# A change to a kernel

A Trainium2 kernel in raw Bass. Each change is traced through the code before it is run; then its result is given, and at the end why.

## The inputs

From the reference program:

~~~python
D_MODEL = 1024
BATCH = 1
SEQ = 512
DEPTH = 1
DEC_BATCH = 1
DEC_SEQ = 512
PAST_LEN = 128
GRID_W = 64
HA = 4
DK_A = 128
DV_A = 128
CONV_K = 5
CHUNK = 64
HB = 8
DH_B = 64
WIN_ROWS = 8
WIN_COLS = 16
N_EXPERTS = 16
EC_FACTOR = 2
D_EXPERT = 2048
RMS_EPS = 1e-6
N_MOD = 6
A_QKV_W = HA * DK_A * 2 + HA * DV_A
A_Z_W = HA * DV_A
A_W = HA * DV_A
B_W = HB * DH_B
IN_WIDTHS = (A_QKV_W, A_Z_W, 2 * HA, 2 * HA, B_W, B_W, B_W, D_MODEL, D_MODEL)
IN_WIDTH = sum(IN_WIDTHS)
kernel_name = "hybrid_deltanet_natten_ec_moe_encoder"
_drawn_inputs = setup_inputs
def setup_inputs(seed: int = 0) -> dict:
    key = jax.random.key(seed)
    ks = jax.random.split(key, 24)
    nrm = lambda k, shp, s: jax.random.normal(k, shp, jnp.float32) * s
    dt = jnp.exp(jax.random.uniform(ks[10], (DEPTH, 2, HA), jnp.float32,
                                    minval=float(np.log(1e-3)), maxval=float(np.log(1e-1))))
    return {
        "x_prompt": nrm(ks[0], (BATCH, SEQ, D_MODEL), 1.0),
        "x_sample": nrm(ks[1], (DEC_BATCH, DEC_SEQ, D_MODEL), 1.0),
        "c_prompt": nrm(ks[2], (BATCH, D_MODEL), 1.0),
        "c_sample": nrm(ks[3], (DEC_BATCH, D_MODEL), 1.0),
        "w_ada": nrm(ks[4], (DEPTH, D_MODEL, N_MOD * D_MODEL), D_MODEL ** -0.5),
        "b_ada": nrm(ks[5], (DEPTH, N_MOD * D_MODEL), 0.02),
        "norm1_g": 1.0 + nrm(ks[6], (DEPTH, D_MODEL), 0.02),
        "w_in": nrm(ks[7], (DEPTH, D_MODEL, IN_WIDTH), D_MODEL ** -0.5),
        "conv_w": nrm(ks[8], (DEPTH, CONV_K, A_QKV_W), CONV_K ** -0.5),
        "a_log": jnp.log(jax.random.uniform(ks[9], (DEPTH, 2, HA), jnp.float32, minval=1.0, maxval=16.0)),
        "dt_bias": dt + jnp.log(-jnp.expm1(-dt)),
        "gn_w": 1.0 + nrm(ks[11], (DEPTH, DV_A), 0.02),
        "rpb": nrm(ks[12], (DEPTH, HB, 2 * WIN_ROWS - 1, 2 * WIN_COLS - 1), 0.02),
        "w_oa": nrm(ks[13], (DEPTH, A_W, D_MODEL), A_W ** -0.5),
        "w_ob": nrm(ks[14], (DEPTH, B_W, D_MODEL), B_W ** -0.5),
        "w_out": nrm(ks[15], (DEPTH, D_MODEL, D_MODEL), D_MODEL ** -0.5),
        "norm2_g": 1.0 + nrm(ks[16], (DEPTH, D_MODEL), 0.02),
        "w_router": nrm(ks[17], (DEPTH, D_MODEL, N_EXPERTS), D_MODEL ** -0.5),
        "w_gate": nrm(ks[18], (DEPTH, N_EXPERTS, D_MODEL, D_EXPERT), D_MODEL ** -0.5),
        "w_up": nrm(ks[19], (DEPTH, N_EXPERTS, D_MODEL, D_EXPERT), D_MODEL ** -0.5),
        "w_down": nrm(ks[20], (DEPTH, N_EXPERTS, D_EXPERT, D_MODEL), D_EXPERT ** -0.5),
        "final_g": 1.0 + nrm(ks[21], (D_MODEL,), 0.02),
    }
def setup_inputs(seed=0):
    import zlib
    import numpy as np
    out = dict(_drawn_inputs(seed))
    spreads = {}
    factors = {'norm1_g': 3.298, 'gn_w': 4.468, 'rpb': 7.283, 'norm2_g': 2.814, 'final_g': 2.756}
    for name, (base, spread) in spreads.items():
        noise = np.random.default_rng([zlib.crc32(name.encode()), seed]).standard_normal(out[name].shape)
        drawn = base * np.exp(spread * noise) if base else spread * noise
        out[name] = __import__('jax').numpy.asarray(drawn.astype(out[name].dtype))
    for name, factor in factors.items():
        out[name] = (out[name] * factor).astype(out[name].dtype)
    return out
~~~

## The kernel

This version passes the check below. Parts that the changes do not touch are left out, as marked.

~~~python
from contextlib import ExitStack
import concourse.bass as bass
from concourse import mybir
F32 = mybir.dt.float32
F32R = mybir.dt.float32r
U32 = mybir.dt.uint32
ALU = mybir.AluOpType
ACT = mybir.ActivationFunctionType
AX_X = mybir.AxisListType.X
P = 128
D_MODEL = 1024
SEQ = 512
GROUPS = 2
TOK = GROUPS * SEQ
KD = D_MODEL // P
TPG = SEQ // P
# ... lines 17 to 23 left out
NCHUNK = SEQ // CHUNK
HB = 8
DH = 64
# ... lines 27 to 37 left out
OFF_QB = OFF_SMALL + 4 * HA
OFF_GA = OFF_QB + 3 * HB * DH
# ... lines 40 to 43 left out
EARLY_TILES = (3 * HB * DH + 2 * D_MODEL) // P
GATE_TILE = 3 * HB * DH // P
# ... lines 46 to 62 left out
    def __init__(self, eng, sem, before=0):
        self.eng, self.sem, self.before, self.n = eng, sem, before, 0
# ... lines 65 to 78 left out
    for sem in sems:
        eng.sem_inc(sem, 1)
def shared_buffers(nc, ctx):
    def sb(name, shape, dt=F32):
        return ctx.enter_context(nc.sbuf_tensor(name, shape, dt))
# ... lines 84 to 93 left out
def first_buffers(nc, ctx, m):
    def sb(name, shape):
        return ctx.enter_context(nc.sbuf_tensor(name, shape, F32))
    def sem(name):
        return ctx.enter_context(nc.semaphore(name))
    first = {"levelmask": sb("levelmask", [P, 2, LEVELS, CHUNK]), "posmask": sb("posmask", [P, 2, CHUNK]),
             "uptoc": sb("uptoc", [P, 2, CHUNK]), "identc": sb("identc", [P, CHUNK]),
             "cqkv": sb("cqkv", [P, 2, 3, SEQ])}
# ... lines 102 to 118 left out
    first["wg_in"] = [sem(f"wg_in{i}") for i in range(2)]
# ... lines 120 to 123 left out
PROJ_TILES = A_TILES + GATE_TILE
# ... lines 125 to 141 left out
def phase_front(nc, a, m, ps, conv_dram, early_dram, mod_dram, first):
    NU = PROJ_TILES * GROUPS
# ... lines 144 to 150 left out
    with ExitStack() as ctx:
        def sb(name, shape, dt=F32):
            return ctx.enter_context(nc.sbuf_tensor(name, shape, dt))
        sems = []
        def sem(name):
            sems.append(nc.alloc_semaphore(name))
            return sems[-1]
        hT, hh, hl, tab = m["hT"], m["hh"], m["hl"], m["tab"]
# ... lines 159 to 259 left out
        with nc.Block() as block:
            @block.sync
            def _(sp):
# ... lines 263 to 347 left out
            def _(pool):
# ... lines 349 to 431 left out
            def _(pe):
# ... lines 433 to 533 left out
            def _(act):
# ... lines 535 to 554 left out
                def split(tile):
                    act.wait_ge(w_in[tile % 4], 16 * (tile // 4 + 1))
                    if tile >= 3:
                        act.wait_ge(proj_ps, GROUPS * (tile - 2))
                    act.activation(whi[tile % 3][:, :, :], wraw[tile % 4], ACT.Copy).then_inc(whi_done, 1)
# ... lines 560 to 637 left out
            def _(dve):
# ... lines 639 to 663 left out
                def split(tile):
                    dve.wait_ge(whi_done, tile + 1)
                    if tile == 0:
                        dve.wait_ge(ada_ps, 4)
                    dve.tensor_tensor(wlo[tile % 3][:, :, :], wraw[tile % 4], whi[tile % 3][:, :, :].bitcast(F32), ALU.subtract).then_inc(wlo_done, 1)
# ... lines 669 to 687 left out
                def decay(part):
# ... lines 689 to 707 left out
                    elif part == 3:
# ... lines 709 to 713 left out
                        dve.tensor_tensor(rest[:, :, :], ps[:, 7, 192:256].rearrange("p (t h) -> p t h", t=NT),
                                          tab[:, CUM, :, :], ALU.subtract).then_inc(cum_sb, 1)
# ... lines 716 to 737 left out
                split(0)
# ... lines 739 to 756 left out
                split(1)
                split(2)
                for u in range(NU):
                    if u in n_conv:
                        convolve(u)
                    if u % GROUPS == 1 and u // GROUPS + 3 < PROJ_TILES:
                        split(u // GROUPS + 3)
# ... lines 764 to 779 left out
def load_pair(eng, early_dram, first, h):
    v = early_dram[0:GATE_TILE * P, :].rearrange("(b h p) (g t) -> b h p g t", p=P, b=3, g=GROUPS)
    eng.dma_start(first["qT"][h % 2], v[0, h]).then_inc(first["qk_in"][h % 2], 16)
    eng.dma_start(first["kT"][h % 2], v[1, h]).then_inc(first["qk_in"][h % 2], 16)
def load_v(eng, early_dram, first, h):
    v = early_dram[0:GATE_TILE * P, :].rearrange("(b h p) (g t) -> b h p g t", p=P, b=3, g=GROUPS)
    src = v[2, h]
    for g in range(GROUPS):
# ... lines 788 to 796 stand in the diff
    NC1 = NCHUNK - 1
    SPLIT = NCHUNK // 2
# ... lines 799 to 803 left out
    with ExitStack() as ctx:
        def sb(name, shape, dt=F32):
            return ctx.enter_context(nc.sbuf_tensor(name, shape, dt))
        sems = []
        def sem(name):
            sems.append(nc.alloc_semaphore(name))
# ... lines 810 to 824 stand in the diff
        xb = sb("xb", [P, 2, TPG, CHUNK])
        xT = sb("xTd", [P, 2, TPG, CHUNK])
# ... lines 827 to 847 left out
        gram_ps = sem("gram_ps")
# ... lines 849 to 851 left out
        qeT_ps = sem("qeT_ps")
# ... lines 853 to 860 left out
        kd_done = sem("kd_done")
# ... lines 862 to 868 left out
        u_sb = [sem(f"u_sb{d}") for d in range(2)]
# ... lines 870 to 878 left out
        ro_done = sem("ro_done")
# ... lines 880 to 885 stand in the diff
            return c // 2, HALVES[c % 2]
# ... lines 887 to 898 left out
        with nc.Block() as block:
            @block.sync
            def _(sp):
                load_gate(sp, a, first, 0)
                for n in range(2, NU):
# ... lines 904 to 907 left out
                for i in range(4):
# ... lines 909 to 914 stand in the diff
                def times(dst, src, quantity, n, d):
                    return pool.tensor_tensor(dst[:, :, :], src[:, :, :], bcast(tab[:, quantity, tiles(n), head(n, d)], 2, P), ALU.mult)
                def make_kd(n):
                    pool.wait_ge(kn_done, n + 1)
                    for d in range(2):
                        if n >= 1:
                            pool.wait_ge(kv_ps[d], n * NC1)
                        times(kd[d], kn, EREST, n, d).then_inc(kd_done, 1)
# ... lines 923 to 928 left out
                def make_qe(n):
                    pool.wait_ge(qn_done, n + 1)
                    if n >= 1:
                        pool.wait_ge(qeT_ps, 2 * n)
                    for d in range(2):
                        times(qe[d], qn, ECUM, n, d).then_inc(qe_done, 1)
                def make_kbe(n):
                    pool.wait_ge(kn_done, n + 1)
                    for d in range(2):
                        if n >= 1:
                            pool.wait_ge(w_ps, n)
                        times(kbe[d], kn, BECUM, n, d).then_inc(kbe_done, 1)
                def make_inv0(n, d):
# ... lines 942 to 947 left out
                    pool.tensor_tensor(inv[:, d, :, :], bcast(identc[:, :], 1, TPG), inv[:, d, :, :],
                                       ALU.subtract).then_inc(inv0_done, 1)
# ... lines 950 to 959 left out
                for n in range(NU):
                    if n + 1 < NU:
# ... lines 962 to 965 left out
                    if n + 1 < NU:
# ... lines 967 to 970 left out
                make_ro(NU - 1)
            @block.tensor
            def _(pe):
# ... lines 974 to 994 left out
                def out_turn(n):
                    pe.wait_ge(on_done, n + 1)
                    pe.wait_ge(kn_done, min(n + 3, NU))
# ... lines 998 to 1012 left out
                def channels(n, i):
                    if n >= 1:
                        pe.wait_ge(u_sb[i], n)
                    pe.wait_ge((kn_done, qn_done)[i], n + 1)
                    turn(i, (kn, qn)[i], chn_ps)
                def gram(n, i):
# ... lines 1019 to 1024 left out
                    for t in range(TPG):
                        for half in HALVES:
                            mm = pe.matmul(ps[half, (4, 3)[i], t * CHUNK:(t + 1) * CHUNK], (knT, qnT)[i][:, t, half], knT[:, t, half],
                                           start=True, stop=True)
                    mm.then_inc(gram_ps, 1)
# ... lines 1030 to 1086 left out
                def upd(n, lv):
                    pe.wait_ge(y_sb, n * LV + lv + 1)
                    pe.wait_ge(invT_sb, n * LV + lv + 1)
                    if lv < LV - 1:
                        for t2 in range(TPG // 2):
                            for d in range(2):
                                for h in range(2):
                                    for tp in ((0, 1), (1, 0))[h]:
                                        src = HALVES[tp]
                                        slot = 2 * t2 + h
                                        lo = d * P + t2 * CHUNK
                                        mm = pe.matmul(ps[HALVES[h], tp, lo:lo + CHUNK], invT[src, d, slot, :], xb[src, d, slot, :],
# ... lines 1099 to 1126 left out
                def scan_ws(n, i):
                    for d in range(2):
                        t, half = place(chunks(d)[i])
                        pe.wait_ge(state_done[d], n * NC1 + i)
# ... lines 1131 to 1134 left out
                def scan_kv(n, i):
                    for d in range(2):
                        if i == 0:
                            pe.wait_ge(kd_done, 2 * n + 2)
                            pe.wait_ge(u_sb[d], n + 1)
                        else:
                            pe.wait_ge(vnew_done[d], n * NC1 + i)
                    if i < NC1:
# ... lines 1143 to 1150 left out
                def out_states(n, tiles, begin):
                    if begin:
                        pe.wait_ge(qk_done, min(n + 2, NU))
# ... lines 1154 to 1162 left out
                def out_chunks(n, tiles):
                    pe.wait_ge(vnew_done[0], (n + 1) * NC1)
                    pe.wait_ge(vnew_done[1], (n + 1) * NC1)
                    for t in tiles:
                        for d in range(2):
                            for half in HALVES:
# ... lines 1169 to 1174 stand in the diff
                channels(0, 0)
                channels(0, 1)
# ... lines 1177 to 1181 left out
                for n in range(NU):
                    more = n + 1 < NU
                    for lv in range(LV):
                        y(n, lv)
                        inv_turn(n, lv)
                        if n >= 1:
                            if SPLIT + lv < NCHUNK:
                                scan_ws(n - 1, SPLIT + lv)
# ... lines 1190 to 1196 left out
                        if n >= 1:
                            if SPLIT + lv < NC1:
                                scan_kv(n - 1, SPLIT + lv)
# ... lines 1200 to 1205 left out
                        if lv == 2 and more:
                            rows(n + 1)
                        if lv == 4 and more:
# ... lines 1209 to 1212 left out
                    if more:
                        channels(n + 1, 0)
# ... lines 1215 to 1220 stand in the diff
                    if n >= 1:
                        out_turn(n - 1)
# ... lines 1223 to 1233 stand in the diff
                        tok_v(n + 1)
# ... lines 1235 to 1245 stand in the diff
                def decay(n):
                    act.wait_ge(diff_done, 2 * TPG * (n + 1))
                    act.activation(both(dec[:, :, :, :]), both(dec[:, :, :, :]), ACT.Exp, scale=-1.0).then_inc(dec_done, 1)
                def channels(n, i):
                    act.wait_ge(chn_ps, 2 * n + i + 1)
                    if n >= 1:
                        act.wait_ge(gram_ps, 2 * n)
                    act.activation((knT, qnT)[i][:, :, :], ps[:, i, :], ACT.Copy).then_inc(chn_sb, 1)
                def qe_turned(n, d):
                    act.wait_ge(qeT_ps, 2 * n + d + 1)
                    if n >= 2:
                        act.wait_ge(o_ps, n - 1)
                    act.activation(qeT[n % 2][d][:, :, :], ps[:, 4 + d, :], ACT.Copy).then_inc(qeT_sb, 1)
                def x_turned(n):
# ... lines 1260 to 1262 left out
                    act.activation(both(xT[:, :, :, :]), ps[:, 3, :], ACT.Copy).then_inc(xturn_sb, 1)
                def qk_turned(n):
# ... lines 1265 to 1267 left out
                    act.activation(both(qkT[n % 2][:, :, :, :]), ps[:, 2, :], ACT.Copy).then_inc(qkT_sb, 1)
                def inverse_turned(n, lv):
# ... lines 1270 to 1272 left out
                    if lv < LV - 1:
                        for d in range(2):
                            ins = act.activation(slots(invT, d, 0), crossed(4, 5, d), ACT.Copy)
                        ins.then_inc(invT_sb, 1)
                    else:
                        act.activation(invT[:, :, :, :], pair(4, 5), ACT.Copy).then_inc(invT_sb, 1)
# ... lines 1279 to 1286 left out
                def make_vb(n, d):
# ... lines 1288 to 1290 left out
                    for t in range(TPG):
                        tt = n % GROUPS * TPG + t
                        ins = act.activation(vb[d][:, t, :], ps[:, 2, t * P:(t + 1) * P], ACT.Copy,
# ... lines 1294 to 1301 left out
                for n in range(NU):
                    more = n + 1 < NU
                    make_vb(n, 0)
                    for lv in range(LV):
                        inverse_turned(n, lv)
                        if lv == 0:
                            make_vb(n, 1)
                        if lv == 1:
# ... lines 1310 to 1315 stand in the diff
                        for i in range(4):
                            act.wait_ge(first["out_kept"][i], 16 * GROUPS * PROJ_TILES // 4)
                    act.wait_ge(w_ps, n + 1)
                    for i in range(2):
                        act.activation(wT[:, :, :, i, :].rearrange("p d t c -> p (d t) c"),
                                       ps[:, 4 + i, :].rearrange("p (k c) -> p k c", c=CHUNK), ACT.Copy).then_inc(w_sb, 1)
                    if more:
                        channels(n + 1, 0)
                        channels(n + 1, 1)
# ... lines 1325 to 1331 stand in the diff
                    h = n // GROUPS
                    dve.tensor_tensor(dst[:, :, :], ps[:, src, :].rearrange("p (t c) -> p t c", t=TPG),
                                      bcast(rqk[:, h, b, tiles(n)], 2, P), ALU.mult).then_inc(done, 1)
                def make_kn(n):
                    dve.wait_ge(tokk_ps, n + 1)
                    if n >= 1:
                        dve.wait_ge(kd_done, 2 * n)
                        dve.wait_ge(kbe_done, 2 * n)
                        dve.wait_ge(chn_ps, 2 * n)
                    normalize(kn, 1, 2, n, kn_done)
                def make_qn(n):
# ... lines 1343 to 1346 left out
                    normalize(qn, 0, 3, n, qn_done)
                def differences(n, d):
# ... lines 1349 to 1351 left out
                    for t in range(TPG):
                        tt = n % GROUPS * TPG + t
                        lo = d * HW + t * CHUNK
                        dve.scalar_tensor_tensor(out=dec[:, d, t, :], in0=ps[:, 5 if n == 0 else 2, lo:lo + CHUNK],
                                                 scalar=tab[:, CUM, tt, head(n, d):head(n, d) + 1], in1=posmask[:, d, :],
                                                 op0=ALU.subtract, op1=ALU.add).then_inc(diff_done, 1)
                def make_x(n, d):
                    dve.wait_ge(gram_ps, 2 * n + 1)
# ... lines 1360 to 1368 left out
                def make_qk(n):
                    dve.wait_ge(gram_ps, 2 * n + 2)
# ... lines 1371 to 1385 left out
                def gated_out(n):
                    h, g = divmod(n, GROUPS)
# ... lines 1388 to 1392 left out
                def scan_vnew(n, i):
                    for d in range(2):
                        t, half = place(chunks(d)[i])
                        dve.wait_ge(ws_ps[d], n * NC1 + i)
                        dve.tensor_tensor(vnew[d][half, t, :], vnew[d][half, t, :], ps[half, 6 + d, 0:P],
                                          ALU.subtract).then_inc(vnew_done[d], 1)
                def scan_state(n, i):
                    for d in range(2):
                        c = chunks(d)[i]
                        dve.wait_ge(kv_ps[d], n * NC1 + i + 1)
# ... lines 1403 to 1423 left out
                def inverse(n, lv):
                    dve.wait_ge(upd_ps, n * LV + lv + 1)
                    if lv < LV - 1:
                        for d in range(2):
                            ins = dve.tensor_tensor(slots(inv, d, 1), slots(inv, d, 1), crossed(0, 1, d), ALU.subtract)
                        ins.then_inc(inv_done, 1)
                    else:
                        dve.tensor_tensor(invT[:, :, :, :], invT[:, :, :, :], pair(0, 1), ALU.subtract).then_inc(inv_done, 1)
# ... lines 1432 to 1437 left out
                for n in range(NU):
                    more = n + 1 < NU
                    for lv in range(LV):
                        i = SPLIT + lv
# ... lines 1442 to 1444 left out
                        if lv == 4 and more:
                            differences(n + 1, 1)
                        inverse(n, lv)
                        if n >= 1 and i < NC1:
# ... lines 1449 to 1451 left out
                        if lv == 3 and more:
# ... lines 1453 to 1458 stand in the diff
                    for d in range(2):
# ... lines 1460 to 1462 left out
                        dve.tensor_copy(vnew[d][:, :, :].rearrange("p t c -> p (t c)"), ps[:, d, :]).then_inc(u_sb[d], 1)
# ... lines 1464 to 1470 left out
                    if more:
# ... lines 1472 to 1474 left out
                    if more:
# ... lines 1476 to 1481 left out
                for i in range(SPLIT, NCHUNK):
                    scan_vnew(NU - 1, i)
                    if i < NC1:
                        scan_state(NU - 1, i)
                mean_square(NU - 1)
                normed_out(NU - 1)
                gated_out(NU - 1)
        nc.clear_and_free_semaphores(sems)
        nc.all_engine_barrier()
def phase_attention(nc, a, m, ps, early_dram, first, late):
    NW = PAIRS * GROUPS * 2 * TPG
    PER_PAIR = NW // PAIRS
    GTILES = 2 * KD
    GUNITS = GTILES * GROUPS
    TERMS = 3 * KD
    PER_SLOT = GUNITS * TERMS // NW
# ... lines 1498 to 1500 left out
    SET = 4
    hh, hl = m["hh"], m["hl"]
    rel, outside = first["rel"], first["outside"]
    with ExitStack() as ctx:
        def sb(name, shape, dt=F32):
            return ctx.enter_context(nc.sbuf_tensor(name, shape, dt))
        def sem(name):
            return ctx.enter_context(nc.semaphore(name))
# ... lines 1509 to 1520 left out
        wg = first["wg"]
        sb("same_offset_g", [P, 94])
        ghi = [sb(f"ghi{i}", [P, KD, P], F32R) for i in range(2)]
        glo = [sb(f"glo{i}", [P, KD, P], F32R) for i in range(2)]
        gates_out = sb("gates_out", [P, GROUPS, SEQ])
        gst = [gates_out[:, g, :] for g in range(GROUPS)]
        wg_in = first["wg_in"]
        ghi_done = sem("ghi_done")
        glo_done = sem("glo_done")
        gate_ps = sem("gate_ps")
        gate_sb = sem("gate_sb")
        gate_out = [sem(f"gate_out{g}") for g in range(GROUPS)]
# ... lines 1533 to 1547 left out
        def unit(w):
            h, r = divmod(w, PER_PAIR)
            g, r = divmod(r, 2 * TPG)
            t, hp = divmod(r, 2)
# ... lines 1552 to 1556 left out
        NSET = NW // SET
# ... lines 1558 to 1567 left out
            lo = w % SET // 2 * 2 * P
            return ps[:, bank + w % 2, lo:lo + 2 * P]
# ... lines 1570 to 1579 stand in the diff
                        sp.wait_ge(vt_ps, GROUPS * h)
                        load_v(sp, early_dram, first, h)
# ... lines 1582 to 1588 stand in the diff
            @block.gpsimd
            def _(pool):
# ... lines 1591 to 1594 left out
                for h in range(PAIRS):
                    for hp in range(2):
                        if h >= 1:
                            pool.wait_ge(sc_done, PER_PAIR * h - (1 - hp))
                        for kind, (x0, x1) in enumerate(KINDS):
# ... lines 1600 to 1602 left out
                            pool.tensor_tensor(bias[:, hp, at].rearrange("p (x r) -> p x r", r=8),
                                               src.rearrange("p (x r) -> p x r", r=RPB_R)[:, :, 0:8],
                                               outside[:, at].rearrange("p (x r) -> p x r", r=8),
                                               ALU.subtract).then_inc(bias_done, 1)
# ... lines 1607 to 1622 stand in the diff
                        if r == TERMS - 1:
                            mm.then_inc(gate_ps, 1)
# ... lines 1625 to 1650 left out
                def values(pair):
                    h, g, _, t = unit(2 * pair)
# ... lines 1653 to 1662 left out
                for s in range(NSET + 2):
                    if s < NSET:
# ... lines 1665 to 1670 left out
                        turn_v(h, g)
                    if 1 <= s < NSET + 1:
# ... lines 1673 to 1695 stand in the diff
                    act.wait_ge(pT_ps, (v // SET + 1) * SET)
                    if v >= SET:
                        act.wait_ge(pv_ps, v // SET * (SET // 2))
                    act.activation(pT[:, v % SET, :], at(v, 4), ACT.Copy).then_inc(pT_sb, 1)
                def expose(w):
# ... lines 1701 to 1704 left out
                    if w >= 2 * SET:
                        act.wait_ge(rden_done, w - 2 * SET + 1)
# ... lines 1707 to 1717 stand in the diff
                            act.wait_ge(pv_ps, PER_HEADS * (h - 1) + (g + 1) * TPG)
                        act.activation(vtok[0:CHUNK, g, 0, :], ps[0:CHUNK, 6 + g, 0:P], ACT.Copy)
                        act.activation(vtok[CHUNK:P, g, TPG, :], ps[CHUNK:P, 6 + g, 0:P], ACT.Copy)
                        act.activation(vtok[:, g, 1:TPG, :], ps[:, 6 + g, P:], ACT.Copy).then_inc(vtok_sb, 1)
                    if s >= 1:
                        for v in range(SET * (s - 1), SET * s):
                            keep_probs(v)
# ... lines 1725 to 1739 stand in the diff
                    n = width(t)
                    if g == 0 and t == 0:
# ... lines 1742 to 1746 left out
                    dve.tensor_tensor(sc[:, w % SET, 0:n], at(w, 2)[:, 0:n], bias[:, hp, b0:b0 + n],
                                      ALU.subtract).then_inc(sc_done, 1)
                    dve.wait_ge(sc_done, w + 1)
                    dve.tensor_reduce(low[:, w % SET:w % SET + 1], sc[:, w % SET, 0:n], AX_X, ALU.min).then_inc(low_done, 1)
                def scale(v):
# ... lines 1752 to 1755 left out
                    if v >= 2 * SET:
                        dve.wait_ge(scaled, v - 2 * SET + 1)
# ... lines 1758 to 1764 stand in the diff
                            biased(w)
                        for w in range(SET * s, SET * (s + 1)):
                            scale(w)
                    if s in OUT_AT:
                        h, g = OUT_AT[s]
                        dve.wait_ge(pv_ps, PER_HEADS * h + (g + 1) * TPG)
# ... lines 1771 to 1778 stand in the diff
HALF = KD * FW // 2
TURNS = [("u", 0), ("g", 1), ("u", 1), ("d", 0), ("g", 2), ("u", 2), ("d", 1), ("g", 3), ("u", 3), ("d", 2), ("g", 0), ("d", 3)]
TURNS_LAST = TURNS[:10] + TURNS[11:]
RAW_SLOTS = 8
def load_half(eng, a, raw, raw_in, e, kind, n, half, slot, ahead=0):
# ... lines 1784 to 1790 left out
    eng.dma_start(raw[slot].rearrange("p (k n) -> p k n", k=k), src.rearrange("p e k n -> p (e k) n")).then_inc(raw_in[slot], 16)
def load_widen(eng, a, late, j):
    raw, got = late["wj_raw"][j % 2], late["wj_in"][j % 2]
    col = slice(j * P, (j + 1) * P)
    eng.dma_start(raw[:, 0:HA, :], a["w_oa"].rearrange("a (k p) n -> p (a k) n", p=P)[:, :, col]).then_inc(got, 16)
    eng.dma_start(raw[:, HA:KD, :], a["w_ob"].rearrange("a (k p) n -> p (a k) n", p=P)[:, :, col]).then_inc(got, 16)
def load_merge_gate(eng, early_dram, late, job):
    j, g = divmod(job, GROUPS)
    gates_v = early_dram[GATE_TILE * P:, :].rearrange("(b j p) t -> p b j t", p=P, b=2)
    eng.dma_start(late["graw"][job % 3][:, :, :], gates_v[:, :, j, g * SEQ:(g + 1) * SEQ]).then_inc(late["graw_in"][job % 3], 16)
def late_buffers(nc, outer, m):
    late = {"graw_in": [outer.enter_context(nc.semaphore(f"graw_in{i}")) for i in range(3)],
            "wj_in": [outer.enter_context(nc.semaphore(f"wj_in{i}")) for i in range(2)]}
    with ExitStack() as ctx:
        def sb(name, shape, dt=F32):
            return ctx.enter_context(nc.sbuf_tensor(name, shape, dt))
        late["graw"] = [sb(f"graw{i}", [P, 2, SEQ]) for i in range(3)]
        wj_raw1 = sb("wj_raw1", [P, KD, P])
        with ExitStack() as after:
            def sb2(name, shape):
                return after.enter_context(nc.sbuf_tensor(name, shape, F32))
            late["mul2row"] = sb2("mul2row", [P, GROUPS, D_MODEL])
            late["shift2"] = sb2("shift2", [P, GROUPS, D_MODEL])
            late["xm"] = sb2("xm", [P, 2, D_MODEL])
            late["h2"] = sb2("h2", [P, 2, D_MODEL])
# ... lines 1816 to 1824 left out
def phase_out(nc, a, m, ps, late, early_dram, mod_dram, x2_dram, h2_dram, raw, raw_in, split):
# ... lines 1826 to 1834 left out
    a_hi, a_lo, wout_hi, wout_lo = (split[n] for n in ("a_hi", "a_lo", "wout_hi", "wout_lo"))
    with ExitStack() as ctx:
        def sb(name, shape, dt=F32):
            return ctx.enter_context(nc.sbuf_tensor(name, shape, dt))
        def sem(name):
            return ctx.enter_context(nc.semaphore(name))
# ... lines 1841 to 1853 left out
        first = sb("first_token", [PARTS * NR, 1])
# ... lines 1855 to 1910 left out
        with nc.Block() as block:
            @block.sync
            def _(sp):
# ... lines 1914 to 1976 left out
            def _(pool):
# ... lines 1978 to 2007 left out
            def _(pe):
# ... lines 2009 to 2077 left out
            def _(act):
# ... lines 2079 to 2129 left out
            def _(dve):
# ... lines 2131 to 2230 left out
                st.did(dve.tensor_copy(m["gates"][:, :], ps[:, 1, 0:NE]))
                st.did(dve.tensor_copy(m["token"][:, 0:NE], ps[:, 1, NE:2 * NE]))
                st.settle()
def phase_experts(nc, a, m, ps, x2_dram, h2_dram, raw, raw_in, y):
    NH = 2 * len(TURNS)
    PART_SLOTS, AHEAD = 6, 4
    FIRST = 2
    at = {turn: 2 * i for i, turn in enumerate(TURNS)}
    with ExitStack() as ctx:
        def sb(name, shape, dt=F32):
            return ctx.enter_context(nc.sbuf_tensor(name, shape, dt))
        def sem(name):
            return ctx.enter_context(nc.semaphore(name))
# ... lines 2244 to 2302 left out
        with nc.Block() as block:
            @block.sync
            def _(sp):
# ... lines 2306 to 2326 left out
            def _(pool):
# ... lines 2328 to 2343 left out
                    pool.tensor_copy(gate[:, :], m["gates"][:, bass.ds(e, 1)]).then_inc(gate_ready, 1)
# ... lines 2345 to 2365 left out
            def _(pe):
# ... lines 2367 to 2393 left out
                def body(e, last):
# ... lines 2395 to 2402 left out
                    for x in range(2 * len(turns(last))):
                        kind, n, half = piece(last, x)
                        slot = (FIRST + x) % PART_SLOTS
# ... lines 2406 to 2444 left out
            def _(act):
# ... lines 2446 to 2456 left out
                def high(e, x):
                    slot = (FIRST + x) % RAW_SLOTS
# ... lines 2459 to 2472 left out
                def body(e, last):
                    count = 2 * len(turns(last))
# ... lines 2475 to 2504 left out
            def _(dve):
# ... lines 2506 to 2521 left out
                def low(e, x):
                    slot = (FIRST + x) % PART_SLOTS
# ... lines 2524 to 2532 left out
                def body(e, last):
                    count = 2 * len(turns(last))
# ... lines 2535 to 2575 left out
def build(nc, a, y):
# ... lines 2577 to 2580 left out
    early_dram = nc.dram_tensor("early_dram", (EARLY_TILES * P, TOK), F32).ap()
    with ExitStack() as outer:
        ps = outer.enter_context(nc.psum_tensor("ps", [P, 8, 512], F32))
# ... lines 2584 to 2588 left out
        with ExitStack() as alias:
            split = {name: alias.enter_context(nc.sbuf_tensor(name, [P, KD, TOK], F32R)) for name in ("wout_hi", "a_lo")}
# ... lines 2591 to 2595 left out
        with ExitStack() as ctx:
            m.update(shared_buffers(nc, ctx))
            first = first_buffers(nc, ctx, m)
            with ExitStack() as early:
                early.enter_context(nc.sbuf_tensor("kept_for_h_high", [P, KD * TOK], F32))
                m["xt"] = early.enter_context(nc.sbuf_tensor("xt", [P, NT, D_MODEL], F32))
                early.enter_context(nc.sbuf_tensor("kept_for_out", [P, 4, SEQ], F32))
                m["ada_early"] = early.enter_context(nc.sbuf_tensor("ada_early", [P, 3, 4 * ADA_BLOCK], F32))
            m["hh"], m["hl"] = [ctx.enter_context(nc.sbuf_tensor(name, [P, KD, TOK], F32R)) for name in ("h_high", "h_low")]
# ... lines 2605 to 2608 left out
        with ExitStack() as ctx:
            for name in ("graw", "wj_raw"):
                ctx.enter_context(nc.sbuf_tensor(f"kept_{name}", [P, 3 if name == "graw" else 1, TOK], F32))
            split["a_hi"] = ctx.enter_context(nc.sbuf_tensor("a_hi", [P, KD, TOK], F32R))
            split["wout_lo"] = ctx.enter_context(nc.sbuf_tensor("wout_lo", [P, KD, D_MODEL], F32R))
# ... lines 2614 to 2635 left out
~~~

## The check

Each version is built for the chip and then run in the instruction-level simulator with its race detector on. The run must end, and the outputs must be finite and agree with the reference within bounds. A version can fail by a data race, a semaphore race, a deadlock, NaN or inf, wrong values, a read of memory that it has not written, or a refusal by the build. The simulator fills memory that was never written with NaN and refuses most reads of bytes that still belong to an earlier tile. The race detector takes semaphore waits and drains, with what follows from them, as order. Queue order serves between TensorE's matmuls and transposes, except in the row-tile case below; on another engine it does not order a compute instruction's write after an earlier compute instruction's read, whatever the distance. It also counts as data races, when nothing orders them, two engines on one PSUM bank and 32-partition quadrant, reads included; two matmuls from different row tiles of one tiling mode into one bank and quadrant; and two Pool instructions in which different Q7 cores both read or both write the same 16 partitions, the cores being counted from each operand's start partition. A wait on an engine's compute instruction covers its earlier compute instructions. Most reads of SBUF or PSUM bytes last written under another tensor's name are refused, padding included.

## Change 1, to the kernel above

~~~diff
--- before.py
+++ after.py
@@ -788,9 +788,12 @@
         ends = src[:, g, :].rearrange("p (b c) -> p b c", c=CHUNK)[:, 0:NCHUNK:NCHUNK - 1, :]
         eng.dma_start(first["vT"][:, g, 0:P].rearrange("p (b c) -> p b c", c=CHUNK), ends).then_inc(first["v_in"], 16)
     eng.dma_start(first["vT"][:, :, P:], src[:, :, CHUNK:SEQ - CHUNK]).then_inc(first["v_in"], 16)
+def gate_slot(tile):
+    return (0, 1) if tile == 0 else ((tile - 1) % 2, (tile - 1) // 2 + (2 if tile % 2 else 1))
 def load_gate(eng, a, first, tile):
     w = a["w_in"].rearrange("a (k p) n -> p (a k) n", p=P)
-    eng.dma_start(first["wg"][tile % 2], w[:, :, OFF_GA + tile * P:OFF_GA + (tile + 1) * P]).then_inc(first["wg_in"][tile % 2], 16)
+    slot = gate_slot(tile)[0]
+    eng.dma_start(first["wg"][slot], w[:, :, OFF_GA + tile * P:OFF_GA + (tile + 1) * P]).then_inc(first["wg_in"][slot], 16)
 def phase_deltanet(nc, a, m, ps, conv_dram, early_dram, first):
     NU = HA * GROUPS
     LV = LEVELS - 1
@@ -810,15 +813,18 @@
             return sems[-1]
         vnew = [sb(f"vnew{d}", [P, TPG, P]) for d in range(2)]
         wT = sb("wT", [P, 2, TPG, 2, CHUNK])
-        qn = sb("qn", [P, TPG, P])
-        kn = sb("kn", [P, TPG, P])
-        qnT = sb("qnT", [P, TPG, P])
-        knT = sb("knT", [P, TPG, P])
+        with ExitStack() as spent:
+            def sb2(name):
+                return spent.enter_context(nc.sbuf_tensor(name, [P, TPG, P], F32))
+            qn, kn, qnT, knT, qe0, qe1 = [sb2(name) for name in ("qn", "kn", "qnT", "knT", "qe0", "qe1")]
+        qe = [qe0, qe1]
+        gd_hi = sb("gd_hi", [P, KD, P], F32R)
+        gd_lo = sb("gd_lo", [P, KD, P], F32R)
+        gd_out = sb("gd_out", [P, GROUPS, SEQ])
         vb = [sb(f"vb{d}", [P, TPG, P]) for d in range(2)]
         spare = m["obT"][:, :, :].rearrange("p h t -> p (h t)")
         kbe = [spare[:, d * SEQ:(d + 1) * SEQ].rearrange("p (t c) -> p t c", t=TPG) for d in range(2)]
         kd = [spare[:, (2 + d) * SEQ:(3 + d) * SEQ].rearrange("p (t c) -> p t c", t=TPG) for d in range(2)]
-        qe = [sb(f"qe{d}", [P, TPG, P]) for d in range(2)]
         qeT = [[sb(f"qeT{i}{d}", [P, TPG, P]) for d in range(2)] for i in range(2)]
         gsum = [sb(f"gsum{d}", [P, TPG, CHUNK]) for d in range(2)]
         dec = sb("dec", [P, 2, TPG, CHUNK])
@@ -880,6 +886,11 @@
         on_done = sem("on_done")
         oT_ps = sem("oT_ps")
         oa_done = sem("oa_done")
+        gdhi_done = sem("gdhi_done")
+        gdlo_done = sem("gdlo_done")
+        gd_ps = sem("gd_ps")
+        gd_sb = sem("gd_sb")
+        gd_kept = sem("gd_kept")
         def chunks(d):
             return range(NCHUNK) if d == 0 else range(NCHUNK - 1, -1, -1)
         def place(c):
@@ -909,6 +920,8 @@
                     sp.wait_ge(first["out_kept"][i], 16 * GROUPS * PROJ_TILES // 4)
                 sp.wait_ge(tokv_ps, NU)
                 load_pair(sp, early_dram, first, 0)
+                sp.wait_ge(gdlo_done, 1)
+                load_gate(sp, a, first, 1)
                 load_v(sp, early_dram, first, 0)
             @block.gpsimd
             def _(pool):
@@ -1169,6 +1182,20 @@
                                 mm = pe.matmul(ps[half, 3, t * P:(t + 1) * P], qkT[n % 2][half, d, t, :], vnew[d][half, t, :],
                                                start=False, stop=d == 1, skip_group_check=True)
                     return mm
+                products = iter(range(GROUPS * 3 * KD))
+                def gates(count):
+                    for _ in range(count):
+                        g, r = divmod(next(products), 3 * KD)
+                        k, term = divmod(r, 3)
+                        if g == 0 and r == 0:
+                            pe.wait_ge(gdlo_done, 1)
+                            pe.wait_ge(u_sb[0], NU)
+                            pe.wait_ge(u_sb[1], NU)
+                        w = (gd_hi, gd_hi, gd_lo)[term][:, k, :]
+                        x = (m["hh"], m["hl"], m["hh"])[term][:, k, g * SEQ:(g + 1) * SEQ]
+                        mm = pe.matmul(ps[:, g, :], w, x, start=(r == 0), stop=(r == 3 * KD - 1))
+                        if r == 3 * KD - 1:
+                            mm.then_inc(gd_ps, 1)
                 tok_k(0)
                 tok_q(0)
                 rows(0)
@@ -1215,6 +1242,8 @@
                     scan_ws(n, 1)
                     if more:
                         gram(n + 1, 0)
+                    else:
+                        gates(3)
                     scan_kv(n, 1)
                     if more:
                         tok_q(n + 1)
@@ -1223,11 +1252,19 @@
                     scan_ws(n, 2)
                     if more:
                         channels(n + 1, 1)
+                    else:
+                        gates(3)
                     scan_kv(n, 2)
+                    if not more:
+                        gates(2)
                     scan_ws(n, 3)
                     if more:
                         x_turn(n + 1)
+                    else:
+                        gates(3)
                     scan_kv(n, 3)
+                    if not more:
+                        gates(2)
                     if more:
                         qe_turn(n + 1, 0)
                         qe_turn(n + 1, 1)
@@ -1235,11 +1272,15 @@
                 for i in range(SPLIT, NCHUNK):
                     scan_ws(NU - 1, i)
                     if i < NC1:
+                        gates(3)
                         scan_kv(NU - 1, i)
+                        gates(2)
                 out_states(NU - 1, (1, 2), True)
                 out_states(NU - 1, (0, 3), False)
                 out_chunks(NU - 1, (1, 2))
                 out_chunks(NU - 1, (0, 3)).then_inc(o_ps, 1)
+                gates(GROUPS * 3 * KD - 3 * 3 - 2 * 2 - (NC1 - SPLIT) * 5)
+                assert not list(products)
                 out_turn(NU - 1)
             @block.scalar
             def _(act):
@@ -1310,6 +1351,11 @@
                             qk_turned(n)
                     if more:
                         decay(n + 1)
+                    else:
+                        act.wait_ge(kd_done, 2 * NU)
+                        act.wait_ge(gram_ps, 2 * NU)
+                        act.wait_ge(first["wg_in"][0], 16)
+                        act.activation(gd_hi[:, :, :], first["wg"][0], ACT.Copy).then_inc(gdhi_done, 1)
                     if n >= 1:
                         squares(n - 1)
                     if n == 0:
@@ -1325,7 +1371,18 @@
                         x_turned(n + 1)
                         qe_turned(n + 1, 0)
                         qe_turned(n + 1, 1)
+                gates_v = early_dram[GATE_TILE * P:, :].rearrange("(j p) t -> j p t", p=P)
+                def keep_gate(g):
+                    act.wait_ge(gd_ps, g + 1)
+                    if g == 0:
+                        act.wait_ge(qeT_ps, 2 * NU)
+                    act.activation(gd_out[:, g, :], ps[:, g, :], ACT.Copy).then_inc(gd_sb, 1)
+                    act.wait_ge(gd_sb, g + 1)
+                    act.dma_start(gates_v[0][:, g * SEQ:(g + 1) * SEQ], gd_out[:, g, :]).then_inc(gd_kept, 16)
+                keep_gate(0)
                 squares(NU - 1)
+                keep_gate(1)
+                act.wait_ge(gd_kept, 32)
             @block.vector
             def _(dve):
                 def normalize(dst, b, src, n, done):
@@ -1453,6 +1510,9 @@
                             differences(n + 1, 0)
                     if more:
                         make_kn(n + 1)
+                    else:
+                        dve.wait_ge(gdhi_done, 1)
+                        dve.tensor_tensor(gd_lo[:, :, :], first["wg"][0], gd_hi[:, :, :].bitcast(F32), ALU.subtract).then_inc(gdlo_done, 1)
                     if n == 0:
                         for i in range(4):
                             dve.wait_ge(first["out_kept"][i], 16 * GROUPS * PROJ_TILES // 4)
@@ -1570,10 +1630,10 @@
         with nc.Block() as block:
             @block.sync
             def _(sp):
-                load_gate(sp, a, first, 1)
+                load_gate(sp, a, first, 2)
                 load_pair(sp, early_dram, first, 1)
-                for tile in range(2, GTILES):
-                    sp.wait_ge(glo_done, tile - 1)
+                for tile in range(3, GTILES):
+                    sp.wait_ge(glo_done, tile - 2)
                     load_gate(sp, a, first, tile)
                     h = tile // 4 + 1
                     if tile % 4 == 2 and h < PAIRS:
@@ -1582,7 +1642,7 @@
                     if tile % 4 == 1 and 2 <= h < PAIRS:
                         sp.wait_ge(s_ps, PER_PAIR * (h - 1))
                         load_pair(sp, early_dram, first, h)
-                sp.wait_ge(gate_out[0], 16 * (KD + 1))
+                sp.wait_ge(gate_out[0], 16 * KD)
                 load_merge_gate(sp, early_dram, late, 0)
                 sp.wait_ge(glo_done, GTILES - 1)
                 load_widen(sp, a, late, 0)
@@ -1607,16 +1667,16 @@
             @block.tensor
             def _(pe):
                 ident = m["ident"][:, :]
-                products = iter(range(GUNITS * TERMS))
+                products = iter(range(GROUPS * TERMS, GUNITS * TERMS))
                 def gates(count):
                     for _ in range(count):
                         u, r = divmod(next(products), TERMS)
                         k, term = divmod(r, 3)
                         tile, g = divmod(u, GROUPS)
                         if r == 0:
-                            pe.wait_ge(glo_done, tile + 1)
-                            if u >= 2:
-                                pe.wait_ge(gate_sb, u - 1)
+                            pe.wait_ge(glo_done, tile)
+                            if tile >= 2:
+                                pe.wait_ge(gate_sb, u - 1 - GROUPS)
                         w = (ghi, ghi, glo)[term][tile % 2][:, k, :]
                         x = (hh, hl, hh)[term][:, k, g * SEQ:(g + 1) * SEQ]
                         mm = pe.matmul(ps[:, u % 2, :], w, x, start=(r == 0), stop=(r == TERMS - 1))
@@ -1673,23 +1733,24 @@
                         for w in range(SET * (s - 1), SET * s):
                             turn(w)
                     if s < NSET:
-                        gates(2 * TERMS)
+                        gates((GTILES - 1) * GROUPS * TERMS // NSET)
                 assert not list(products)
             @block.scalar
             def _(act):
                 gates_v = early_dram[GATE_TILE * P:, :].rearrange("(j p) t -> j p t", p=P)
                 def split(tile):
-                    act.wait_ge(wg_in[tile % 2], 16 * (tile // 2 + 1))
-                    if tile >= 2:
-                        act.wait_ge(gate_ps, GROUPS * (tile - 1))
-                    act.activation(ghi[tile % 2][:, :, :], wg[tile % 2][:, :, :], ACT.Copy).then_inc(ghi_done, 1)
+                    slot, loads = gate_slot(tile)
+                    act.wait_ge(wg_in[slot], 16 * loads)
+                    if tile >= 3:
+                        act.wait_ge(gate_ps, GROUPS * (tile - 2))
+                    act.activation(ghi[tile % 2][:, :, :], wg[slot][:, :, :], ACT.Copy).then_inc(ghi_done, 1)
                 def keep_gate(u):
                     tile, g = divmod(u, GROUPS)
-                    act.wait_ge(gate_ps, u + 1)
-                    if tile >= 1:
-                        act.wait_ge(gate_out[g], 16 * tile)
+                    act.wait_ge(gate_ps, u + 1 - GROUPS)
+                    if tile >= 2:
+                        act.wait_ge(gate_out[g], 16 * (tile - 1))
                     act.activation(gst[g], ps[:, u % 2, :], ACT.Copy).then_inc(gate_sb, 1)
-                    act.wait_ge(gate_sb, u + 1)
+                    act.wait_ge(gate_sb, u + 1 - GROUPS)
                     act.dma_start(gates_v[tile][:, g * SEQ:(g + 1) * SEQ], gst[g]).then_inc(gate_out[g], 16)
                 def keep_probs(v):
                     h, g, hp, t = unit(v)
@@ -1707,11 +1768,8 @@
                     act.activation(pr[:, w % SET, 0:width(t)], sc[:, w % SET, 0:width(t)], ACT.Exp, scale=-1.0,
                                    bias=low[:, w % SET:w % SET + 1],
                                    accum_out=den[:, w % (2 * SET):w % (2 * SET) + 1]).then_inc(exp_done, 1)
-                split(0)
+                split(1)
                 for s in range(NSET + 1):
-                    if s >= 1:
-                        keep_gate(2 * s - 2)
-                        keep_gate(2 * s - 1)
                     for h, g in V_AT.get(s, ()):
                         act.wait_ge(vt_ps, GROUPS * h + g + 1)
                         if h >= 1:
@@ -1725,15 +1783,18 @@
                     if s < NSET:
                         for w in range(SET * s, SET * (s + 1)):
                             expose(w)
-                        if s + 1 < GTILES:
-                            split(s + 1)
+                        if s >= 1:
+                            keep_gate(2 * s)
+                            keep_gate(2 * s + 1)
+                        if s + 2 < GTILES:
+                            split(s + 2)
                 for g in range(GROUPS):
-                    act.wait_ge(gate_out[g], 16 * GTILES)
+                    act.wait_ge(gate_out[g], 16 * (GTILES - 1))
             @block.vector
             def _(dve):
                 def split(tile):
-                    dve.wait_ge(ghi_done, tile + 1)
-                    dve.tensor_tensor(glo[tile % 2][:, :, :], wg[tile % 2][:, :, :], ghi[tile % 2][:, :, :].bitcast(F32),
+                    dve.wait_ge(ghi_done, tile)
+                    dve.tensor_tensor(glo[tile % 2][:, :, :], wg[gate_slot(tile)[0]][:, :, :], ghi[tile % 2][:, :, :].bitcast(F32),
                                       ALU.subtract).then_inc(glo_done, 1)
                 def biased(w):
                     h, g, hp, t = unit(w)
@@ -1758,7 +1819,7 @@
                     dve.reciprocal(rden[:, at8], den[:, at8]).then_inc(rden_done, 1)
                     dve.wait_ge(rden_done, v + 1)
                     dve.tensor_scalar(pr[:, v % SET, 0:n], pr[:, v % SET, 0:n], rden[:, at8], None, ALU.mult).then_inc(scaled, 1)
-                split(0)
+                split(1)
                 for s in range(NSET + 2):
                     if s < NSET:
                         for w in range(SET * s, SET * (s + 1)):
@@ -1771,8 +1832,8 @@
                         dst = m["obT"][:, h, g * SEQ:(g + 1) * SEQ]
                         dve.tensor_copy(dst.rearrange("p (r c) -> p r c", r=ROWS),
                                         ps[:, 6 + g, :].rearrange("p (c r) -> p r c", r=ROWS)).then_inc(ob_done, 1)
-                    if s < NSET and s + 1 < GTILES:
-                        split(s + 1)
+                    if s < NSET and s + 2 < GTILES:
+                        split(s + 2)
 QUARTERS = 4
 FW = D_EXPERT // QUARTERS
 FT = FW // P
~~~

### Trace

1. Diff in order.
 - `gate_slot`/`load_gate`: tile to slot and load count for `wg`, `wg_in`.
 - Deltanet buffers: `qn..qe1` move into a closed stack; `gd_hi`, `gd_lo`, `gd_out` follow at the same addresses.
 - Five new semaphores `gdhi_done`, `gdlo_done`, `gd_ps`, `gd_sb`, `gd_kept`.
 - Deltanet SP: waits `gdlo_done`, then loads gate tile 1, before `load_v(0)`.
 - Deltanet PE: `gates` into banks 0 and 1, spread over the tail of unit NU-1.
 - Deltanet ACT: `gd_hi` copy, `keep_gate(0)`, `keep_gate(1)`, final wait.
 - Deltanet DVE: `gd_lo` subtraction.
 - Attention SP: starts with tile 2, loop is `range(3, GTILES)`, wait `tile - 2`, `gate_out` threshold 16*KD.
 - Attention PE: products start at 48, shifted waits, a new count per set.
 - Attention ACT and DVE: `split` and `keep_gate` renumbered and moved.

2. `gate_slot`: tile 0 gives (0,1), tile 1 (0,2), tile 2 (1,1), tile 3 (0,3), tile 4 (1,2), tile 15 (0,9). Slot 0 holds tiles 0,1,3,5,...,15, which is nine loads. The counts agree.

3. Aliases: each of the six `sb2` buffers is 4*128*4 = 2048 bytes. `gd_hi` (8*128*4 = 4096) lies on `qn`,`kn`; `gd_lo` on `qnT`,`knT`; `gd_out` (2*512*4 = 4096) on `qe0`,`qe1`. Is anything still reading when they are overwritten? ACT waits `kd_done >= 2*NU` and `gram_ps >= 2*NU`. Pool's last read of `kn` is `make_kd`, gated by the previous unit's last `kv_ps`. PE's reads of `kn`, `qn`, `knT`, `qnT` precede the last gram in its queue. `gd_out` waits `qeT_ps >= 2*NU`, the last read of `qe`. Pool's exact loop order is left out; no printed line shows a reader left over.

4. Each new buffer is written under its own name before it is read: `gd_hi` by ACT then DVE and PE, `gd_lo` by DVE then PE, `gd_out` by ACT then DMA after `gd_sb`. The ACT copy to F32R and the DVE bitcast subtract use SBUF operands only.

5. PSUM banks 0 and 1 in the tail: the last DVE readers are the `vnew` copies from `ps[:, d, :]`, which raise `u_sb[d]`. `gates` waits for both at NU. The printed scan reads are in bank 6+d and the outputs in bank 3; the kv lines are left out. In earlier units `channels(n + 1, i)` writes the same two banks, and those calls are skipped in the last unit. ACT reads bank 0 after `gd_ps >= 1` while PE fills bank 1, so the banks differ.

6. Counts: the tail gives 3+3+2+3+2 = 13, the loop i=4,5,6 gives 15, and the remainder is 48-13-15 = 20. `gd_ps` reaches 1 at product 24, inside the first 28, so `keep_gate(0)` before `squares(NU-1)` does not need later ACT work. `gd_ps` 2 comes before `out_turn(NU-1)`, which depends on `squares`; `o_ps` is raised earlier still. No cycle appears here.

7. Gate slot 0 is rewritten by load 1 after `gdlo_done >= 1`, which follows the ACT and DVE reads. `wg_in[0]` goes 16 then 32, and the ACT wait for 16 is past before load 1 is issued. `gd_kept` is waited only at its full 32.

8. Attention arithmetic: 15*2*24/16 = 45 products per set, and 16*45 = 720 = 768-48. `keep_gate(2s)` for tile s needs 48s products; PE has issued 45(s+1) by the end of set s, and at s=15 both are 720. `gate_sb` wait for u=4: u-1-2 = 1, the unit two before. `glo_done >= tile` for tile 1 is 1. `gate_out[0] >= 16*KD` is tiles 1 to 8, so tile 8 has landed and tile 0 landed in the phase before.

9. Attention SP, run by hand. The loop body does more than load gates:
 `h = tile // 4 + 1`
 `if tile % 4 == 2 and h < PAIRS:` then `sp.wait_ge(vt_ps, GROUPS * h)` and `load_v(sp, early_dram, first, h)`.
 PAIRS is HB/2 = 4, and NW = 4*2*2*4 = 64 agrees with NSET = 16.
 With `range(2, GTILES)`: tile 2 gives h=1, tile 6 h=2, tile 10 h=3, tile 14 h=4, excluded. So `load_v` ran for 1, 2 and 3.
 With `range(3, GTILES)`: tile 3 fails `% 4 == 2`; the first hit is tile 6 with h=2. Is `load_v` for h=1 issued elsewhere? The opening now has `load_gate(2)` and `load_pair(1)` only; deltanet issues `load_v(...0)`. The hunk lines and the two printed ones cover this loop body without a gap. `load_v(1)` is gone.
 The pairs of q and k are unaffected: `load_pair` hits at tile 5 (h=2) and tile 9 (h=3), and pair 1 is loaded at the start.

10. Consequence. Each `load_v` raises `v_in` by 3*16 = 48 (two end loads for g=0,1 and one middle load). After deltanet `v_in` is 48. At tile 6 SP waits `vt_ps >= 4`, i.e. all turns of pair 1. `turn_v(1, 0)` sits in left-out lines; `v_in` is the semaphore that the `load_v` DMAs into `vT` raise, so the passing version likely has PE wait for the second load, 96. That increment can come only from a `load_v` behind SP's wait for `vt_ps >= 4`. PE waits for SP, SP waits for PE. SP then never loads gate tile 7 either. Even with a looser wait, `v_in` ends at 144 instead of 192 over the four pairs, so a wait for the fourth load is never met. If no count were waited on at all, pair 1 would reuse pair 0's values and be wrong; a load semaphore with no count is the less likely reading.

11. Weighing. Slot numbering, aliases, banks and counts close on the printed lines, save for the unseen Pool order. The lost tile-2 trip of the SP loop is certain on every schedule: the v load of pair 1 is never issued, and SP's tile-6 wait needs PE work that needs that load. The forecast is a hang in the attention phase, with wrong values as the weaker alternative.

Verdict before the run: it deadlocks (chance of passing: 3 in 100).

### Result

The version deadlocked.

~~~text
DeadlockException: Deadlock detected!
simulate(): machine quiescent with 17 timeline(s) still parked — deadlock:
  core 0 I-11042: parked on SemWait { wait: SyncWait { sync_type: semaphore, id: 138, ant_name: Some("vt_ps"), wait_mode: sem_ge_imm, wait_value: Some(3), wait_reg: None }, receive_overhead_ns: 4 }
  core 0 I-11758: parked on SemWait { wait: SyncWait { sync_type: semaphore, id: 144, ant_name: Some("exp_done"), wait_mode: sem_ge_imm, wait_value: Some(17), wait_reg: None }, receive_overhead_ns: 11 }
  core 0 I-9442: parked on SemWait { wait: SyncWait { sync_type: semaphore, id: 138, ant_name: Some("vt_ps"), wait_mode: sem_ge_imm, wait_value: Some(4), wait_reg: None }, receive_overhead_ns: 0 }
  core 0 I-9496: parked on SemWait { wait: SyncWait { sync_type: semaphore, id: 142, ant_name: Some("sc_done"), wait_mode: sem_ge_imm, wait_value: Some(31), wait_reg: None }, receive_overhead_ns: 35 }
[cut]
~~~

## Trying a fix

Steps 9 and 10 found it. The cut message shows SP's `vt_ps` wait for 4 against a scalar wait for 3, pair 1's first turn. A repair must restore `load_v(1)`; residue 3 does so and keeps each later gate tile's distance from its earlier split.

~~~diff
--- before.py
+++ after.py
@@ -1637,5 +1637,5 @@
                     load_gate(sp, a, first, tile)
                     h = tile // 4 + 1
-                    if tile % 4 == 2 and h < PAIRS:
+                    if tile % 4 == 3 and h < PAIRS:
                         sp.wait_ge(vt_ps, GROUPS * h)
                         load_v(sp, early_dram, first, h)
~~~

Tiles 3, 7 and 11 now load v for pairs 1, 2 and 3, behind `vt_ps` 2, 4 and 6; tile 15 stays excluded. Gate tile 4h is the first behind such a wait, and its split stands in the set where tile 4h - 1 was split before. The left-out turn order and an attention-phase race hidden by the hang remain risks. No buffer or count changes, so a pass is likely. Chance of passing: 88 in 100.

The patched version passed the check.

The run confirms that `load_v` for pair 1 was what was missing and that the turn order in the left-out lines suits the new place; the patched version was not run on a chip. The patch cures the fault. It gives up no part of the change: the `load_v` calls of pairs 2 and 3 only move behind the loads of gate tiles 7 and 11. It does not show that the old residue 2 would hang for those pairs.

## Why change 1 failed

The rule that decides is in the code: a semaphore wait ends only if some instruction makes the increment it counts and does not itself stand behind that wait. In the first kernel `range(2, GTILES)` protected these lines, since its first trip met `tile % 4 == 2` and so supplied pair 1's load. A chip would hang too; the Trainium skill's page on debugging hangs lists unsatisfiable semaphore waits as a cause.

The trace in hindsight. Step 9 decided it by running the loop body at tiles 2, 3 and 6; step 10 predicted the SP wait that the message shows.

One number in step 8 is false: "`keep_gate(2s)` for tile s needs 48s products". Its wait is `gate_ps >= 2s - 1`, so it needs 24(2s - 1) = 48s - 24; `keep_gate(2s+1)` needs 48s. The totals of 720 still agree.

PE's `v_in` threshold of 96 in step 10 and `PAIRS` = 4 in step 9 rested on left-out lines. The stopped `vt_ps` count fits a PE that halted before pair 1's first turn, but does not show its threshold. No value in the message shows `PAIRS` to be exactly 4; `PER_PAIR` is `GROUPS * 2 * TPG` = 16 whatever `PAIRS` is. Step 3 rested on an unprinted Pool order; that the patched version passes, with the same deltanet lines, settles it for the checker. The trace's weaker alternative, wrong values, did not occur.

To carry over. When a trip of a loop is dropped, for instance because its main load moved elsewhere, run the whole body for that trip and check that every other load and increment it issued under a condition is still issued.
